# A change to a kernel

A Trainium2 kernel in raw Bass. Each change is traced through the code before it is run; then its result is given, and at the end why.

## The inputs

From the reference program:

~~~python
D_MODEL = 1024
BATCH = 1
SEQ = 512
DEPTH = 1
DEC_BATCH = 1
DEC_SEQ = 64
PAST_LEN = 256
CHUNK = 64
Q_BLOCK = 128
N_MEM = 256
FOX_HEADS = 8
FOX_HEAD_DIM = 64
FOX_WIDTH = FOX_HEADS * FOX_HEAD_DIM
MLA_HEADS = 8
MLA_NOPE_DIM = 64
MLA_ROPE_DIM = 32
MLA_V_DIM = 64
MLA_WIDTH = MLA_HEADS * MLA_V_DIM
MLA_Q_RANK = 384
MLA_KV_RANK = 256
MIX_WIDTH = FOX_WIDTH + MLA_WIDTH
MEM_HEADS = 4
MEM_HEAD_DIM = 128
MEM_WIDTH = MEM_HEADS * MEM_HEAD_DIM
D_FF = -(-8 * D_MODEL // (3 * 256)) * 256
ROPE_THETA = 10000.0
RMS_EPS = 1e-6
FORGET_BIAS_INIT = 3.0
FOX_SCALE = FOX_HEAD_DIM ** -0.5
MLA_SCALE = (MLA_NOPE_DIM + MLA_ROPE_DIM) ** -0.5
MEM_SCALE = MEM_HEAD_DIM ** -0.5
IN_SPLITS = (FOX_WIDTH, FOX_WIDTH, FOX_WIDTH, FOX_HEADS, MLA_Q_RANK, MLA_KV_RANK, MLA_ROPE_DIM)
IN_WIDTH = 3 * FOX_WIDTH + FOX_HEADS + MLA_Q_RANK + MLA_KV_RANK + MLA_ROPE_DIM
kernel_name = "hybrid_fox_mla_streaming_step"
~~~

The reference program's inputs, by name, type and shape:

~~~text
x_prompt: float32 [1, 512, 1024]
x_sample: float32 [1, 64, 1024]
mem_prompt: float32 [1, 256, 1024]
cache_fox_k: float32 [1, 1, 256, 8, 64]
cache_fox_v: float32 [1, 1, 256, 8, 64]
cache_fox_logf: float32 [1, 1, 256, 8]
cache_mla_ckv: float32 [1, 1, 256, 256]
cache_mla_kr: float32 [1, 1, 256, 32]
cache_mem_k: float32 [1, 1, 256, 4, 128]
cache_mem_v: float32 [1, 1, 256, 4, 128]
g_mix: float32 [1, 1024]
w_in: float32 [1, 1024, 2216]
b_f: float32 [1, 8]
g_cq: float32 [1, 384]
w_uq: float32 [1, 384, 768]
g_ckv: float32 [1, 256]
w_ukv: float32 [1, 256, 1024]
g_fox_out: float32 [1, 512]
g_mla_out: float32 [1, 512]
w_o: float32 [1, 1024, 1024]
g_mem_src: float32 [1, 1024]
w_mk: float32 [1, 1024, 512]
w_mv: float32 [1, 1024, 512]
g_mem: float32 [1, 1024]
w_mq: float32 [1, 1024, 512]
w_mo: float32 [1, 512, 1024]
g_ffn: float32 [1, 1024]
w_gate: float32 [1, 1024, 2816]
w_up: float32 [1, 1024, 2816]
w_down: float32 [1, 2816, 1024]
g_final: float32 [1024]
~~~

## The kernel

This version passes the check below. Parts that the changes do not touch are left out, as marked.

~~~python
from contextlib import ExitStack
import numpy as np
import concourse.bass as bass
from concourse import mybir
F32 = mybir.dt.float32
F32R = mybir.dt.float32r
BF16 = mybir.dt.bfloat16
ALU = mybir.AluOpType
ACT = mybir.ActivationFunctionType
AX = mybir.AxisListType.X
D = 1024
TP, TS = 512, 64
T = TP + TS
HT = T // 2
PAST = 256
NK = TP + PAST + TS
H, HD = 8, 64
QR, KVR, RD = 384, 256, 32
NM, MH, MD = 256, 4, 128
FF = 2816
KT = D // 128
FT = FF // 128
TT = 5
WB = 1024
SLOTS = 4
RAWS = 2
FOX_SCALE = HD ** -0.5
MLA_SCALE = (HD + RD) ** -0.5
MEM_SCALE = MD ** -0.5
EPS = 1e-6
BIG = 3.0e38
MASKED = -1.0e30
IN_W = 3 * H * HD + H + QR + KVR + RD
TAIL0 = 3 * H * HD
TAIL_W = IN_W - TAIL0
TG = TAIL_W // 2
B_QK = 0
B_V = B_QK + 8
B_TAIL = B_V + 4
B_UQ = B_TAIL + 8
B_UKV = B_UQ + 4
B_WO = B_UKV + 2
B_MKV = B_WO + 8
B_MQ = B_MKV + 8
B_MO = B_MQ + 4
B_FF = B_MO + 8
B_DOWN = B_FF + 2 * FT
B_END = B_DOWN + 32
DOWN_K = (6, 6, 5, 5)
C_ID, C_CAUSAL, C_CHUNK, C_TRI = 0, 128, 256, 384
C_ROPE = C_TRI + 512
C_COS = C_ROPE + T
C_SIN = C_COS + TT * 16
C_END = C_SIN + TT * 16
def tok(tt):
    return 128 if tt < 4 else TS
def build(nc, i_, o_, cum_dram):
    end = nc.sbuf_usable_end
    cursor = (nc.sbuf_base + 63) // 64 * 64
    def place(name, shape, dt, at):
        size = int(np.prod(shape[1:])) * (2 if dt == BF16 else 4)
        assert at + size <= end, (name, at, size, end)
        return nc.alloc_sbuf_tensor_at(name, list(shape), dt, offset=at), at + (size + 63) // 64 * 64
# ... lines 64 to 116 left out
    qh, c = place("qh", [128, 2, T], F32R, hbase)
    ql, c = place("ql", [128, 2, T], F32R, c)
    kh, c = place("kh", [128, 2, NK], F32R, c)
    kl, c = place("kl", [128, 2, NK], F32R, c)
    vh, c = place("vh", [128, 2, 7, 128], F32R, c)
# ... lines 122 to 135 left out
    qmh, c1 = place("qmh", [128, 2, T], F32R, vbase)
    qml, c1 = place("qml", [128, 2, T], F32R, c1)
    kmh, c1 = place("kmh", [128, 2, 512], F32R, c1)
    kml, c1 = place("kml", [128, 2, 512], F32R, c1)
    vmh, c1 = place("vmh", [128, 2, 4, 128], F32R, c1)
    vml, c1 = place("vml", [128, 2, 4, 128], F32R, c1)
# ... lines 142 to 152 left out
    with ExitStack() as ctx:
        ps = ctx.enter_context(nc.psum_tensor("ps", [128, 8, 512], F32))
        flat = ps[:, :, :].rearrange("p a b -> p (a b)")
        sems = {}
        def sem(name):
            if name not in sems:
                sems[name] = ctx.enter_context(nc.semaphore(name))
            return sems[name]
        def two(pair):
            return ps[:, 2 * pair:2 * pair + 2, 0:HT]
        def halves(ap):
            return ap.rearrange("p (a b) -> p a b", a=2)
        G_MIX, G_CQ, G_OUT, G_MEM, G_FFN, G_FIN, G_SRC = 0, 8, 11, 19, 27, 35, 43
        S_BF, S_SUM, S_NMAX, S_RINV, S_SS, S_CLF, S_EPS, S_WAIT = 0, 8, 13, 18, 24, 36, 60, 52
# ... lines 167 to 195 left out
        def dmas(b):
            return 7 if B_UQ <= b < B_UKV else 4 if B_UKV <= b < B_WO else 1
        def loaded(b):
            return 16 * sum(dmas(x) for x in range(b % RAWS, b + 1, RAWS))
        NORMS = dict(mix=8, fox=4, mla=4, mem=8, ffn=8, fin=8)
        sq0, acc0, nth = {}, {}, {}
        for k, name in enumerate(NORMS):
            before = list(NORMS.values())[:k]
            nth[name], sq0[name], acc0[name] = k, sum(before), sum(before) + k
        E_QK, E_UQ, E_UKV, E_WO, E_MQ, E_MO, E_DOWN = 0, 8, 16, 20, 28, 32, 40
        N_MIX, N_OUT, N_MEM, N_FFN = 0, 8, 16, 24
        def wv(b, lo, k, n):
            t = wlo if lo else whi
            return t[:, b % SLOTS, 0:k * n].rearrange("p (k n) -> p k n", k=k)
        class Attn:
            def __init__(self, name, heads):
                self.name, self.heads = name, heads
                self.mem = name == "mem"
                self.prep_a, self.prep_p = sem(f"{name}_prep_a"), sem(f"{name}_prep_p")
                self.qk = sem(f"{name}_qk")
                self.mx, self.ex = sem(f"{name}_mx"), sem(f"{name}_ex")
                self.ri, self.pn = sem(f"{name}_ri"), sem(f"{name}_pn")
                self.tr = sem(f"{name}_tr")
                self.pthi, self.ptlo = sem(f"{name}_pthi"), sem(f"{name}_ptlo")
                self.pv, self.oc, self.o = sem(f"{name}_pv"), sem(f"{name}_oc"), sem(f"{name}_o")
                if name == "fox":
                    self.pthi_t, self.ptlo_t, self.q, self.k, self.v, self.o0 = pthi_f, ptlo_f, qraw, kraw, vraw, 0
                if name == "mla":
                    self.pthi_t, self.ptlo_t, self.q, self.k, self.v, self.o0 = pthi_m, ptlo_m, qm, km, vm, 4
                if self.mem:
                    self.pthi_t, self.ptlo_t, self.q, self.k, self.v = mpth, mptl, mqT, mkT, memv
                self.p = mprobs if self.mem else probs
                self.sfree = self.mx if name == "fox" else self.ex
            def cols(self, u):
                if self.mem:
                    return NM
                return 128 * (u + 1) if u < 4 else PAST + TS
            def rows(self, u):
                return tok(u)
            def score(self, s):
                u = s % 5
                return ps[0:self.rows(u), s % 2, 0:self.cols(u)]
            def blocks(self, u):
                return 2 if self.mem else (u + 1 if u < 4 else 3)
            def turned(self, s):
                u = s % 5
                return ps[:, 3 + s % 2, 0:self.blocks(u) * 128].rearrange("p (b q) -> p b q", q=128)[:, :, 0:self.rows(u)]
            def kept(self, t, u):
                n = self.blocks(u)
                if self.mem:
                    if u == 4:
                        return t[:, 1024:1152].rearrange("p (b q) -> p b q", q=TS)
                    return t[:, 0:1024].rearrange("p (b q) -> p b q", q=512)[:, :, 128 * u:128 * u + 128]
                if u == 4:
                    return t[:, 13 * 128:13 * 128 + 192].rearrange("p (b q) -> p b q", q=TS)
                at, skip = (128, 256) if u == 3 else (128 * u, 0)
                return t[:, at:at + 384 * n].rearrange("p (b q) -> p b q", q=384)[:, :, skip:skip + 128]
        FOX, MLA, MEM = Attn("fox", H), Attn("mla", H), Attn("mem", MH)
        def need(eng, s, value, i=0, per=0):
            if isinstance(i, int):
                if value + per * i > 0:
                    eng.wait_ge(s, value + per * i)
            else:
                eng.wait_ge(s, i * per + value)
# ... lines 260 to 281 left out
        N_IN = len(first_loads)
        N_OUT_NAT, N_OUT_ALL = 8, 10
        block = ctx.enter_context(nc.Block())
        @block.tensor
        def _(pe):
            def product(out, b, pairs, start, stop):
                (lh, ll), (rh, rl) = pairs
                nc.tensor.matmul(out, lh, rh, start=start, stop=False)
                nc.tensor.matmul(out, ll, rh, start=False, stop=False)
                return nc.tensor.matmul(out, lh, rl, start=False, stop=stop)
            def a_block(b, kn, k0, xh, xl, pair, first, last, wait_k=None, weights=None):
                for k in range(kn):
                    if wait_k is not None:
                        pe.wait_ge(s_hlo, wait_k + k + 1)
                    for half in range(2):
                        cols = slice(half * HT, half * HT + HT)
                        w = (weights or (lambda lo, k: wv(b, lo, kn, 128)[:, k, :]))
                        mm = product(ps[:, 2 * pair + half, 0:HT], b, ((w(0, k), w(1, k)),
                                     (xh[:, k0 + k, cols], xl[:, k0 + k, cols])),
                                     first and k == 0, last and k == kn - 1)
                return mm
            def mean_square(name):
                pe.wait_ge(s_acc, acc0[name] + 1 + NORMS[name])
                for half in range(2):
                    mm = nc.tensor.matmul(ps[:, 6 + half, 0:HT], ones[:, :], sqacc[:, half * HT:half * HT + HT],
                                          start=True, stop=True)
                mm.then_inc(s_ms, 1)
            pe.wait_ge(s_in, 16 * N_IN)
            for j in range(KT):
# ... lines 311 to 316 left out
                mm.then_inc(s_tx, 1)
            def qk_body(i, first):
                for c in range(4):
                    b = B_QK + c
                    need(pe, w_lo, b + 1, i, 4)
                    need(pe, s_ev, E_QK + c - 1, i, 4)
                    a_block(b, KT, 0, hhi, hlo, c % 2, True, True,
                            N_MIX if first and c == 0 else None).then_inc(w_used, 1)
            pe.wait_ge(s_x, KT)
            mean_square("mix")
# ... lines 327 to 333 left out
            mm.then_inc(s_rt, 1)
            def b_block(b, kn, k0, width, banks, xh, xl, cols, first, last):
                for k in range(kn):
                    for tt, bank in enumerate(banks):
                        a, n = cols(tt)
                        mm = product(ps[0:n, bank, 0:width], b,
                                     ((xh[:, k0 + k, a:a + n], xl[:, k0 + k, a:a + n]),
                                      (wv(b, 0, kn, width)[:, k, :], wv(b, 1, kn, width)[:, k, :])),
                                     first and k == 0, last and k == kn - 1)
                return mm
# ... lines 344 to 380 left out
            for j in range(3):
                at = 1024 * ((j + 1) % 2)
                if j >= 1:
                    pe.wait_ge(s_tcev, j)
                for tt in range(TT):
                    n = tok(tt)
                    mm = nc.tensor.transpose(flat[:, at + 128 * tt:at + 128 * tt + n],
                                             nat[0:n, tt, H + 128 * j:H + 128 * j + 128], ident[0:n, 0:n])
                mm.then_inc(s_tc, 1)
            for j in range(3):
                at = 1024 * (j % 2)
                pe.wait_ge(s_tcev, 3 + j)
                c0, w = (H + QR + 128 * j, 128) if j < 2 else (H + QR + KVR, RD)
                for tt in range(4):
                    nc.tensor.transpose(flat[0:w, at + 128 * tt:at + 128 * tt + 128], nat[:, tt, c0:c0 + w], ident[:, :])
                for t in range(2):
                    cached = cckv[:, t, 128 * j:128 * j + 128] if j < 2 else ckr[:, t, :]
                    nc.tensor.transpose(flat[0:w, at + TP + 128 * t:at + TP + 128 * t + 128], cached, ident[:, :])
                nc.tensor.transpose(flat[0:w, at + TP + PAST:at + NK], nat[0:TS, 4, c0:c0 + w],
                                    ident[0:TS, 0:TS]).then_inc(s_tc, 1)
            def attention(A):
                h_all = A.heads
                def scores(i, s):
                    u, c = s % 5, s // 5
                    if u == 0:
                        need(pe, A.prep_a, c + 1, i, 2)
                        need(pe, A.prep_p, 3 * c + 3, i, 6)
                    need(pe, A.sfree, s - 1, i, 10)
                    out, nq = A.score(s), A.rows(u)
                    q = slice(128 * u, 128 * u + nq)
                    if A.mem:
                        ks = slice(0, 256) if u < 4 else slice(256, 512)
                        qt, kt = (qmh[:, c, q], qml[:, c, q]), (kmh[:, c, ks], kml[:, c, ks])
                        product(out, None, (qt, kt), True, True).then_inc(A.qk, 1)
                        return
                    ks = slice(0, A.cols(u)) if u < 4 else slice(TP, NK)
                    qt, kt = (qh[:, c, q], ql[:, c, q]), (kh[:, c, ks], kl[:, c, ks])
                    masked = A.name == "fox" or u < 4
                    mm = product(out, None, (qt, kt), True, not masked)
                    if masked:
                        n = nq
                        m = maskb[:, 0 if A.name == "fox" else 1, 0:n]
                        mm = nc.tensor.matmul(out[:, A.cols(u) - n:A.cols(u)], identb[:, 0:n], m, start=False, stop=True)
                    mm.then_inc(A.qk, 1)
                def turn(i, s):
                    u = s % 5
                    need(pe, A.pn, s + 1, i, 10)
                    need(pe, A.ptlo, s - 1, i, 10)
                    n = A.rows(u) if A.mem else 128
                    for kb in range(A.blocks(u)):
                        mm = nc.tensor.transpose(ps[:, 3 + s % 2, 128 * kb:128 * kb + n],
                                                 A.p[0:n, u, 128 * kb:128 * kb + 128], ident[0:n, 0:n])
                    mm.then_inc(A.tr, 1)
                def values(i, c):
                    need(pe, A.ptlo, 5 * c + 5, i, 10)
                    need(pe, A.o, c, i, 2)
                    hc = c % 2
                    for kb in range(2 if A.mem else 4):
                        for lo in range(2):
                            t = A.ptlo_t if lo else A.pthi_t
                            if A.mem:
                                rhs, out = t[:, 512 * kb:512 * kb + 512], ps[:, 5, 0:512]
                                nc.tensor.matmul(out, vmh[:, hc, kb, :], rhs, start=(kb == 0 and lo == 0), stop=(kb == 1 and lo == 1))
                                if lo == 0:
                                    nc.tensor.matmul(out, vml[:, hc, kb, :], rhs, start=False, stop=False)
                            else:
                                rhs, out = t[:, 512 * kb:512 * kb + 512 - 128 * kb], ps[:, 5, 128 * kb:512]
                                nc.tensor.matmul(out, vh[:, hc, kb, :], rhs, start=(kb == 0 and lo == 0), stop=(kb == 3 and lo == 1))
                    n = 2 if A.mem else 3
                    at = 1024 if A.mem else 13 * 128
                    for kb in range(n):
                        for lo in range(2):
                            t = A.ptlo_t if lo else A.pthi_t
                            rhs, out = t[:, at + TS * kb:at + TS * kb + TS], ps[:, 6, 0:TS]
                            v = vmh[:, hc, 2 + kb, :] if A.mem else vh[:, hc, 4 + kb, :]
                            mm = nc.tensor.matmul(out, v, rhs, start=(kb == 0 and lo == 0), stop=(kb == n - 1 and lo == 1))
                            if A.mem and lo == 0:
                                nc.tensor.matmul(out, vml[:, hc, 2 + kb, :], rhs, start=False, stop=False)
                    mm.then_inc(A.pv, 1)
                def pair(i, first):
                    for s in range(10):
                        scores(i, s)
                        if s % 5 == 2 and not (first and s == 2):
                            values(i, s // 5 - 1)
                        if not (first and s < 2):
                            turn(i, s - 2)
                pair(0, True)
                if h_all // 2 > 2:
                    with pe.Fori(1, h_all // 2 - 1) as i:
                        pair(i, False)
                pair(h_all // 2 - 1, False)
                turn(h_all // 2, -2)
                turn(h_all // 2, -1)
                values(h_all // 2, -1)
            pe.wait_ge(s_tcev, 7)
            attention(FOX)
            mean_square("fox")
            for j in range(4):
                pe.wait_ge(w_lo, B_UQ + j + 1)
                uq_n = 2 * j
                for c in range(2):
# ... lines 482 to 520 left out
            def a_loop(base, e0, n0, xh, xl, kn, iters):
                def body(i, first):
                    for c in range(4):
                        need(pe, w_lo, base + c + 1, i, 4)
                        need(pe, s_ev, e0 + c - 1, i, 4)
                        a_block(base + c, kn, 0, xh, xl, c % 2, True, True,
                                n0 if first and c == 0 else None).then_inc(w_used, 1)
                body(0, True)
                if iters > 1:
                    with pe.Fori(1, iters) as i:
                        body(i, False)
# ... lines 532 to 542 left out
            for w in range(2):
                for c in range(4):
# ... lines 545 to 548 left out
                    elif c == 0:
                        pe.wait_ge(s_std, nth["mem"] + 1)
                    b_block(b, 2, 2 * c, 512, (4 + 2 * w, 5 + 2 * w), memT_h, memT_l, tokens, c == 0, c == 3)\
                        .then_inc(w_used, 1)
# ... lines 553 to 565 left out
            mean_square("ffn")
            def ffn(i, first):
                for c in range(4):
                    need(pe, w_lo, B_FF + c + 1, i, 4)
                    if c % 2 == 0:
                        need(pe, s_gr, c // 2 - 1, i, 2)
                    else:
                        need(pe, s_hf, c // 2 - 1, i, 2)
                        if first and c == 3:
                            pe.wait_ge(s_std, nth["ffn"] + 1)
                    a_block(B_FF + c, KT, 0, hhi, hlo, c, True, True,
                            N_FFN if first and c == 0 else None).then_inc(w_used, 1)
            ffn(0, True)
            with pe.Fori(1, FT // 2) as i:
# ... lines 580 to 582 left out
            def down(i, c2):
                k0 = 0
                for c, kn in enumerate(DOWN_K):
                    need(pe, w_lo, B_DOWN + 4 * c2 + c + 1, i, 8)
                    if c == 0:
                        need(pe, s_ev, E_DOWN + c2 - 1, i, 2)
                    a_block(B_DOWN + c, kn, k0, hidhi, hidlo, c2, c == 0, c == 3).then_inc(w_used, 1)
                    k0 += kn
# ... lines 591 to 612 left out
        def _(act):
            copy = ACT.Copy
            def split(c, i=0, per=0):
                act.wait_ge(w_load[c % RAWS], loaded(c) + i * (16 * per // RAWS) if per else loaded(c))
                need(act, w_used, c - SLOTS + 1, i, per)
                nc.scalar.activation(whi[:, c % SLOTS, :], wraw[:, c % RAWS, :], copy).then_inc(w_hi, 1)
            outs = [0]
            def store(dst, src):
                outs[0] += 1
                act.dma_start(dst, src).then_inc(s_out, 16)
            def square(name, j, src, i=0, per=0):
                need(act, s_acc, acc0[name] + j, i, per)
                nc.scalar.activation(tmp2[:, j % 2, :], src, ACT.Square).then_inc(s_sq, 1)
            def std(name, n):
                act.wait_ge(s_ms, nth[name] + 1)
                act.wait_ge(s_const, 1)
                nc.scalar.activation(halves(rstd[:, :]), two(3), ACT.Sqrt, bias=small[:, S_EPS:S_EPS + 1],
                                     scale=1.0 / n).then_inc(s_std, 1)
            def operand(j, n0, src, gain):
                nc.scalar.activation(hhi[:, j, :], src[:, j, :], copy, scale=gains[:, gain + j:gain + j + 1])\
                    .then_inc(s_hhi, 1)
# ... lines 634 to 687 left out
            lf = ropt[:, 120:160].rearrange("p (t h) -> p t h", h=H)
            with nc.allow_non_contiguous_dma(reason="rows of 8"):
                store(o_["p_fox_logf"].rearrange("(t p) n -> p t n", p=128), lf[:, 0:4, :])
                store(o_["s_fox_logf"], lf[0:TS, 4, :])
# ... lines 692 to 694 left out
            for j in range(3):
                act.wait_ge(s_tc, 2 + j)
                at = 1024 * ((j + 1) % 2)
                nc.scalar.activation(cqT[:, j, :], flat[:, at:at + T], copy, scale=gains[:, G_CQ + j:G_CQ + j + 1])\
                    .then_inc(s_tcev, 1)
            for j in range(3):
                act.wait_ge(s_tc, 5 + j)
                at = 1024 * (j % 2)
                if j < 2:
                    nc.scalar.activation(ckvT[:, j, :], flat[:, at:at + NK], copy).then_inc(s_tcev, 1)
                else:
                    nc.scalar.activation(krT[0:RD, :], flat[0:RD, at:at + NK], copy)
                    nc.scalar.activation(krT[64:64 + RD, :], flat[0:RD, at:at + NK], copy).then_inc(s_tcev, 1)
            store(o_["p_mla_ckv"].rearrange("(t p) n -> p t n", p=128), nat[:, 0:4, H + QR:H + QR + KVR])
            store(o_["s_mla_ckv"], nat[0:TS, 4, H + QR:H + QR + KVR])
            store(o_["p_mla_kr"].rearrange("(t p) n -> p t n", p=128), nat[:, 0:4, H + QR + KVR:TAIL_W])
            store(o_["s_mla_kr"], nat[0:TS, 4, H + QR + KVR:TAIL_W])
            def attention(A):
                def prep(i, c):
                    p = c % 2
                    need(act, A.pv, c - 1, i, 2)
                    pair = i + c // 2
                    head = 2 * i + c
                    r = slice(64 * p, 64 * p + 64)
                    if A.mem:
                        nc.scalar.activation(qmh[:, p, :], A.q[:, head, :], copy)
                        nc.scalar.activation(kmh[:, p, :], A.k[:, head, :], copy)
                        nc.scalar.activation(vmh[:, p, :, :], A.v[:, :, bass.ts(head, 128)], copy).then_inc(A.prep_a, 1)
                        return
                    if A.name == "fox":
                        nc.scalar.activation(qh[r, p, :], A.q[r, pair, :], copy)
                    else:
                        nc.scalar.activation(qh[:, p, :], A.q[:, head, :], copy)
                    nc.scalar.activation(kh[r, p, :], A.k[r, pair, :], copy)
                    nc.scalar.activation(vh[:, p, :, 0:64], A.v[:, :, bass.ts(head, 64)], copy).then_inc(A.prep_a, 1)
                def expo(i, s):
                    u = s % 5
                    n, w = A.rows(u), A.cols(u)
                    need(act, A.mx, s + 1, i, 10)
                    if A.name != "fox":
                        need(act, A.tr, s - 4, i, 10)
                    src = A.p[0:n, u, 0:w] if A.name == "fox" else A.score(s)
                    nc.scalar.activation(A.p[0:n, u, 0:w], src, ACT.Exp, bias=small[0:n, S_NMAX + u:S_NMAX + u + 1],
                                         scale=-1.0 if A.name == "fox" else 1.0,
                                         accum_out=small[0:n, S_SUM + u:S_SUM + u + 1]).then_inc(A.ex, 1)
                def turned_hi(i, s):
                    u, c = s % 5, s // 5
                    need(act, A.tr, s + 1, i, 10)
                    if u == 0:
                        need(act, A.pv, c, i, 2)
                    nc.scalar.activation(A.kept(A.pthi_t, u), A.turned(s), copy).then_inc(A.pthi, 1)
                def out(i, c):
                    need(act, A.pv, c + 1, i, 2)
                    if A.mem:
                        nc.scalar.activation(mohi[:, 2 * i + c, :], flat[:, 5 * 512:5 * 512 + T], copy).then_inc(A.oc, 1)
                        return
                    need(act, A.o, c, i, 2)
                    nc.scalar.activation(osum[:, :], flat[64:128, 5 * 512:5 * 512 + T], copy).then_inc(A.oc, 1)
                def pair(i, first, last):
                    for s in range(10):
                        expo(i, s)
                        if not (first and s < 3):
                            turned_hi(i, s - 3)
                        if s % 5 == 3:
                            if not (first and s == 3):
                                out(i, s // 5 - 1)
                            if not (last and s == 8):
                                prep(i, s // 5 + 1)
                np_ = A.heads // 2
                prep(0, 0)
                pair(0, True, False)
                if np_ > 2:
                    with act.Fori(1, np_ - 1) as i:
                        pair(i, False, False)
                pair(np_ - 1, False, True)
                for s in (-3, -2, -1):
                    turned_hi(np_, s)
                out(np_, -1)
            act.wait_ge(s_out, 16 * N_OUT_NAT)
            assert outs[0] == N_OUT_NAT
            act.wait_ge(s_zero, 4)
            act.wait_ge(s_vz, 2)
            attention(FOX)
            act.wait_ge(s_acc, acc0["fox"] + 1)
            act.wait_ge(FOX.o, H)
            for j in range(4):
                square("fox", j, oT[:, j, :])
            std("fox", 512)
            for j in range(3):
                nc.scalar.activation(cqhi[:, j, :], cqT[:, j, :], copy).then_inc(s_chi, 1)
# ... lines 785 to 792 left out
            for g in range(2):
                for t in range(7):
                    act.wait_ge(s_mt, 6 * g + t + 1) if t < 6 else act.wait_ge(w_used, B_UKV + g + 1)
                    rows = 128 if t < 6 else TS
                    nc.scalar.activation(vm[0:rows, t, 256 * g:256 * g + 256], ps[0:rows, 4 + (7 * g + t) % 4, 0:256], copy)\
                        .then_inc(s_vmev, 1)
                split(B_UKV + 4 + g)
            act.wait_ge(s_zero, 6)
            act.wait_ge(s_vz, 3)
            nc.scalar.activation(kh[64:64 + RD, 0, :], krT[64:64 + RD, :], copy)
            nc.scalar.activation(kh[0:RD, 1, :], krT[0:RD, :], copy).then_inc(s_krp, 1)
            act.wait_ge(s_qrope, H)
            act.wait_ge(s_ev, E_UKV + 4)
# ... lines 806 to 819 left out
            def update(name, base, iters, squares=True):
                act.wait_ge(s_acc, acc0[name] + 1)
                with act.Fori(0, iters) as i:
                    for c in range(4):
                        need(act, s_ev, {"mem": E_WO, "ffn": E_MO}[name] + c + 1, i, 4)
                        need(act, s_acc, acc0[name] + c, i, 4)
                        nc.scalar.activation(tmp2[:, c % 2, :], xT[:, 4 * i + c, :], ACT.Square).then_inc(s_sq, 1)
                        split(base + 4 + c, i, 4)
# ... lines 828 to 876 left out
            def final_tile(i):
                nc.scalar.activation(yg[:, i, :], xT[:, i, :], copy, scale=gains[:, bass.ds(i + G_FIN, 1)])\
                    .then_inc(s_yg, 1)
# ... lines 880 to 901 left out
        def _(dve):
            v = nc.vector
            def f(ap):
                return ap.bitcast(F32)
            def start_norm(name):
                need(dve, s_ms, nth[name])
                v.memset(sqacc[:, :], 0.0).then_inc(s_acc, 1)
            def accumulate(name, j, i=0, per=0, slot=None):
                need(dve, s_sq, sq0[name] + j + 1, i, per)
                need(dve, s_acc, acc0[name] + 1 + j, i, per)
                v.tensor_tensor(sqacc[:, :], sqacc[:, :], tmp2[:, j % 2 if slot is None else slot, :], ALU.add)\
                    .then_inc(s_acc, 1)
            def reciprocal_std(name):
                dve.wait_ge(s_std, nth[name] + 1)
                v.reciprocal(rstd[:, :], rstd[:, :]).then_inc(s_rstd, 1)
                dve.wait_ge(s_rstd, nth[name] + 1)
            def operand_lo(j, n0, gain):
                dve.wait_ge(s_hhi, n0 + j + 1)
                v.scalar_tensor_tensor(hlo[:, j, :], xT[:, j, :], gains[:, gain + j:gain + j + 1], f(hhi[:, j, :]),
                                       ALU.mult, ALU.subtract).then_inc(s_hlo, 1)
            v.memset(ones[:, :], 1.0)
            v.memset(small[:, S_EPS:S_EPS + 1], EPS).then_inc(s_const, 1)
# ... lines 924 to 929 left out
            for j in range(8):
# ... lines 931 to 934 left out
                else:
# ... lines 936 to 938 left out
                    v.tensor_tensor(kraw[:, j - 4, TP + PAST:NK], ps[:, b + 1, rest:HT], rstd[:, TP:T], ALU.mult)\
                        .then_inc(s_ev, 1)
            def row_factors(bank, nth_):
                dve.wait_ge(s_rt, nth_)
                v.tensor_copy(rcol[:, 0:4], ps[:, bank, 0:128].rearrange("p (t c) -> p t c", c=32)[:, :, 0])
                v.tensor_copy(rcol[0:TS, 4:5], ps[0:TS, bank, 128:129]).then_inc(s_rcol, 1)
                dve.wait_ge(s_rcol, nth_)
            row_factors(7, 1)
# ... lines 947 to 969 left out
            dve.wait_ge(s_lnf, 2)
            v.tensor_tensor(ropt[:, 120:160], ropt[:, 80:120], ropt[:, 40:80], ALU.subtract).then_inc(s_logf, 1)
            dve.wait_ge(s_sstd, 2)
            v.reciprocal(small[:, S_SS:S_SS + 10], small[:, S_SS:S_SS + 10]).then_inc(s_srstd, 1)
# ... lines 974 to 996 left out
            def attention(A):
                def maxima(i, s):
                    u, c = s % 5, s // 5
                    n, w = A.rows(u), A.cols(u)
                    need(dve, A.qk, s + 1, i, 10)
                    nmax = small[0:n, S_NMAX + u:S_NMAX + u + 1]
                    if A.name == "fox":
                        if u == 0:
                            need(dve, s_nck[c], 16, i, 16)
                        need(dve, A.tr, s - 4, i, 10)
                        at = 0 if u < 4 else TP
                        if not isinstance(i, int):
                            v.memset(small[:, S_WAIT + u:S_WAIT + u + 1], 0.0)
                        v.tensor_tensor_reduce(A.p[0:n, u, 0:w], A.score(s), nck[0:n, c, at:at + w], -1.0, BIG,
                                               ALU.add, ALU.min, nmax).then_inc(A.mx, 1)
                    else:
                        need(dve, A.ex, s - 4, i, 10)
                        v.tensor_reduce(nmax, A.score(s), AX, ALU.max, negate=True).then_inc(A.mx, 1)
                def normalise(i, s):
                    u = s % 5
                    n, w = A.rows(u), A.cols(u)
                    need(dve, A.ex, s + 1, i, 10)
                    rinv = small[0:n, S_RINV + u:S_RINV + u + 1]
                    v.reciprocal(rinv, small[0:n, S_SUM + u:S_SUM + u + 1]).then_inc(A.ri, 1)
                    need(dve, A.ri, s + 1, i, 10)
                    p = A.p[0:n, u, 0:w]
                    v.tensor_scalar(p, p, rinv, None, ALU.mult).then_inc(A.pn, 1)
                def turned_lo(i, s):
                    u = s % 5
                    need(dve, A.pthi, s + 1, i, 10)
                    v.tensor_tensor(A.kept(A.ptlo_t, u), A.turned(s), f(A.kept(A.pthi_t, u)), ALU.subtract)\
                        .then_inc(A.ptlo, 1)
                def out(i, c):
                    need(dve, A.oc, c + 1, i, 2)
                    o = flat[:, 5 * 512:5 * 512 + T]
                    if A.mem:
                        v.tensor_tensor(molo[:, 2 * i + c, :], o, f(mohi[:, 2 * i + c, :]), ALU.subtract).then_inc(A.o, 1)
                        return
                    p = c % 2
                    v.tensor_tensor(oT[64 * p:64 * p + 64, A.o0 + (i - 1 if c < 0 else i), :], o[0:64], osum[:, :], ALU.add)\
                        .then_inc(A.o, 1)
                def pair(i, first):
                    for s in range(10):
                        maxima(i, s)
                        if not (first and s < 1):
                            normalise(i, s - 1)
                        if not (first and s < 3):
                            turned_lo(i, s - 3)
                        if s % 5 == 3 and not (first and s == 3):
                            out(i, s // 5 - 1)
                np_ = A.heads // 2
                pair(0, True)
                if np_ > 2:
                    with dve.Fori(1, np_ - 1) as i:
                        pair(i, False)
                pair(np_ - 1, False)
                normalise(np_, -1)
                for s in (-3, -2, -1):
                    turned_lo(np_, s)
                out(np_, -1)
                dve.wait_ge(A.o, A.heads)
            def group_norm(name, o0):
                start_norm(name)
                for j in range(4):
                    accumulate(name, j)
                reciprocal_std(name)
                for j in range(4):
                    v.scalar_tensor_tensor(oT[:, o0 + j, :], oT[:, o0 + j, :], gains[:, G_OUT + o0 + j:G_OUT + o0 + j + 1],
                                           rstd[:, :], ALU.mult, ALU.mult).then_inc(s_onorm, 1)
            dve.wait_ge(s_out, 16 * N_OUT_NAT)
            attention(FOX)
            start_norm("fox")
            for j in range(4):
                accumulate("fox", j)
            for j in range(3):
                dve.wait_ge(s_chi, j + 1)
                v.tensor_tensor(cqlo[:, j, :], cqT[:, j, :], f(cqhi[:, j, :]), ALU.subtract).then_inc(s_clo, 1)
            for j in range(2):
                dve.wait_ge(s_chi, 3 + j + 1)
                v.tensor_tensor(ckvlo[:, j, :], ckvT[:, j, :], f(ckvhi[:, j, :]), ALU.subtract).then_inc(s_clo, 1)
            for n in range(8):
                dve.wait_ge(s_qcp, n + 1)
                r0 = 64 if n % 2 == 0 else 0
                a, b = slice(r0, r0 + 32), slice(r0 + 32, r0 + 64)
                pr = two(n % 2)
                v.tensor_tensor(halves(tmp2[a, 1, :]), pr[b], halves(rope[b, :]), ALU.mult)
# ... lines 1083 to 1096 left out
            for j in range(KT):
                dve.wait_ge(s_hhi, N_OUT + j + 1)
                v.tensor_tensor(hlo[:, j, :], oT[:, j, :], f(hhi[:, j, :]), ALU.subtract).then_inc(s_hlo, 1)
            def update(name, base):
                start_norm(name)
                with dve.Fori(0, 2) as i:
                    for c in range(4):
                        need(dve, w_used, base + c + 1, i, 4)
                        x = xT[:, 4 * i + c, :]
                        v.tensor_tensor(halves(x), two(c % 2), halves(x), ALU.add).then_inc(s_ev, 1)
                        accumulate(name, c, i, 4)
# ... lines 1108 to 1110 left out
            for kt in range(KT):
                dve.wait_ge(s_mth, kt + 1)
                at = 512 * (kt % 4) + 256 * (kt // 4)
                v.scalar_tensor_tensor(memT_l[:, kt, :], flat[:, at:at + NM], gains[:, G_SRC + kt:G_SRC + kt + 1],
                                       f(memT_h[:, kt, :]), ALU.mult, ALU.subtract).then_inc(s_mtl, 1)
            for j in range(KT):
                operand_lo(j, N_MEM, G_MEM)
# ... lines 1118 to 1133 left out
            with dve.Fori(0, FT // 2) as i:
                for t in range(2):
# ... lines 1136 to 1144 left out
                    need(dve, s_hidhi, t + 1, i, 2)
                    v.tensor_tensor(hidlo[:, 2 * i + t, :], tmp2[:, 1, :], f(hidhi[:, 2 * i + t, :]), ALU.subtract)\
                        .then_inc(s_hidlo, 1)
            start_norm("fin")
            def last_update(i, c):
                need(dve, w_used, B_DOWN + 4 * c + 4, i, 8)
                x = xT[:, 2 * i + c, :]
                v.tensor_tensor(halves(x), two(c), halves(x), ALU.add).then_inc(s_ev, 1)
                accumulate("fin", c, i, 2, slot=0)
# ... lines 1154 to 1159 left out
        def _(pool):
            g = nc.gpsimd
            def rest(c, i=0, per=0):
                need(pool, w_hi, c + 1, i, per)
                g.tensor_tensor(wlo[:, c % SLOTS, :], wraw[:, c % RAWS, :], whi[:, c % SLOTS, :].bitcast(F32),
                                ALU.subtract).then_inc(w_lo, 1)
            def rests(first, count):
                with pool.Fori(0, count // 4) as i:
                    for c in range(4):
                        rest(first + c, i, 4)
            def preps(A):
                def prep(i, p):
                    def own(step):
                        need(pool, A.prep_p, 3 * p + step, i, 6)
                    own(0)
                    need(pool, A.prep_a, p + 1, i, 2)
                    r = slice(64 * p, 64 * p + 64)
                    head = 2 * i + p
                    if A.mem:
                        g.tensor_tensor(qml[:, p, :], A.q[:, head, :], qmh[:, p, :].bitcast(F32), ALU.subtract)\
                            .then_inc(A.prep_p, 1)
                        own(1)
                        g.tensor_tensor(kml[:, p, :], A.k[:, head, :], kmh[:, p, :].bitcast(F32), ALU.subtract)\
                            .then_inc(A.prep_p, 1)
                        own(2)
                        g.tensor_tensor(vml[:, p, :, :], A.v[:, :, bass.ts(head, 128)], vmh[:, p, :, :].bitcast(F32),
                                        ALU.subtract).then_inc(A.prep_p, 1)
                        return
                    rq = r if A.name == "fox" else slice(0, 128)
                    q = A.q[rq, i if A.name == "fox" else head, :]
                    g.tensor_tensor(ql[rq, p, :], q, qh[rq, p, :].bitcast(F32), ALU.subtract).then_inc(A.prep_p, 1)
                    own(1)
                    g.tensor_tensor(kl[r, p, :], A.k[r, i, :], kh[r, p, :].bitcast(F32), ALU.subtract)\
                        .then_inc(A.prep_p, 1)
                    own(2)
                    g.tensor_tensor(vh[:, p, :, 64:128], A.v[:, :, bass.ts(head, 64)], vh[:, p, :, 0:64].bitcast(F32),
                                    ALU.subtract).then_inc(A.prep_p, 1)
                for p in range(2):
                    prep(0, p)
                with pool.Fori(1, A.heads // 2) as i:
                    for p in range(2):
                        prep(i, p)
            rests(0, B_UKV)
            pool.wait_ge(w_used, B_UQ)
            for t in (qh, ql, kh, kl):
                g.memset(t[:, :, :].bitcast(F32), 0.0).then_inc(s_zero, 1)
            preps(FOX)
            for b in range(B_UKV, B_WO + 4):
                rest(b)
            pool.wait_ge(w_used, B_WO)
            for t in (kh, kl):
                g.memset(t[:, :, :].bitcast(F32), 0.0).then_inc(s_zero, 1)
            pool.wait_ge(s_krp, 1)
            g.tensor_tensor(kl[64:64 + RD, 0, :], krT[64:64 + RD, :], kh[64:64 + RD, 0, :].bitcast(F32), ALU.subtract)\
                .then_inc(s_krl, 1)
            pool.wait_ge(s_krl, 1)
            g.tensor_tensor(kl[0:RD, 1, :], krT[0:RD, :], kh[0:RD, 1, :].bitcast(F32), ALU.subtract)\
                .then_inc(s_krl, 1)
            pool.wait_ge(s_krl, 2)
            preps(MLA)
            rests(B_WO + 4, B_MO + 4 - (B_WO + 4))
# ... lines 1221 to 1223 left out
        def _(sp):
            def slot(c, k=None, n=None):
                r = wraw[:, c % RAWS, 0:k * n]
                return r.rearrange("p (k n) -> p k n", k=k)
            def load(c, src, i=0, per=0):
                need(sp, w_lo, c - RAWS + 1, i, per)
                k, n = src.shape[0] // 128, src.shape[1]
                sp.dma_start(slot(c, k, n), src.rearrange("(k p) n -> p k n", p=128)).then_inc(w_load[c % RAWS], 16)
            for dst, src in first_loads[0:3]:
                sp.dma_start(dst, src).then_inc(s_in, 16)
            with nc.allow_non_contiguous_dma(reason="gains onto partitions"):
                for dst, src in first_loads[3:]:
                    sp.dma_start(dst, src).then_inc(s_in, 16)
            def columns(w, first, last, base):
                for i0 in ([0] if first == 0 else []):
                    for c in range(4):
                        load(base + c, w[:, 128 * c:128 * c + 128])
                with sp.Fori(max(first, 1), last) as i:
                    for c in range(4):
                        load(base + c, w[:, bass.ds(512 * i + 128 * c, 128)], i, 4)
            def rows(w, c0, width, base):
                for c in range(4):
                    load(base + c, w[256 * c:256 * c + 256, c0:c0 + width])
# ... lines 1247 to 1319 left out
def kernel(x_prompt, x_sample, mem_prompt, cache_fox_k, cache_fox_v, cache_fox_logf, cache_mla_ckv, cache_mla_kr,
# ... lines 1321 to 1330 left out
    rows = dict(x_prompt=TP, x_sample=TS, mem_prompt=NM, cache_fox_k=PAST, cache_fox_v=PAST, cache_fox_logf=PAST,
                cache_mla_ckv=PAST, cache_mla_kr=PAST, cache_mem_k=NM, cache_mem_v=NM, b_f=1, g_ckv=1, w_in=D, w_uq=QR,
                w_ukv=KVR, w_o=D, w_mk=D, w_mv=D, w_mq=D, w_mo=MH * MD, w_gate=D, w_up=D, w_down=FF)
# ... lines 1334 to 1340 left out
    i_ = {k: nc.dram_tensor(k, a.shape, F32, kind="ExternalInput").ap() for k, a in ins.items()}
    o_ = {k: nc.dram_tensor("out_" + k, shape, F32, kind="ExternalOutput").ap() for k, shape in outs.items()}
    cum = nc.dram_tensor("gate_sums", (H, NK), F32, kind="Internal").ap()
# ... lines 1344 to 1355 left out
~~~

## The check

Each version is built for the chip and then run in the instruction-level simulator with its race detector on. The run must end, and the outputs must be finite and agree with the reference within bounds. A version can fail by a data race, a semaphore race, a deadlock, NaN or inf, wrong values, a read of memory that it has not written, or a refusal by the build. The simulator fills memory that was never written with NaN and refuses most reads of bytes that still belong to an earlier tile.

## Change 1, to the kernel above

~~~diff
--- before.py
+++ after.py
@@ -207,11 +207,13 @@
         def wv(b, lo, k, n):
             t = wlo if lo else whi
             return t[:, b % SLOTS, 0:k * n].rearrange("p (k n) -> p k n", k=k)
+        SCORE_BANK, TURN_BANK = (0, 1, 2, 0, 1), (3, 4, 7, 3, 4)
         class Attn:
             def __init__(self, name, heads):
                 self.name, self.heads = name, heads
                 self.mem = name == "mem"
                 self.prep_a, self.prep_p = sem(f"{name}_prep_a"), sem(f"{name}_prep_p")
+                self.prep_va, self.prep_vp = sem(f"{name}_prep_va"), sem(f"{name}_prep_vp")
                 self.qk = sem(f"{name}_qk")
                 self.mx, self.ex = sem(f"{name}_mx"), sem(f"{name}_ex")
                 self.ri, self.pn = sem(f"{name}_ri"), sem(f"{name}_pn")
@@ -232,14 +234,16 @@
                 return 128 * (u + 1) if u < 4 else PAST + TS
             def rows(self, u):
                 return tok(u)
+            def before(self, s):
+                return s + 1 - (2, 2, 5, 3, 3)[s % 5]
             def score(self, s):
                 u = s % 5
-                return ps[0:self.rows(u), s % 2, 0:self.cols(u)]
+                return ps[0:self.rows(u), SCORE_BANK[u], 0:self.cols(u)]
             def blocks(self, u):
                 return 2 if self.mem else (u + 1 if u < 4 else 3)
             def turned(self, s):
                 u = s % 5
-                return ps[:, 3 + s % 2, 0:self.blocks(u) * 128].rearrange("p (b q) -> p b q", q=128)[:, :, 0:self.rows(u)]
+                return ps[:, TURN_BANK[u], 0:self.blocks(u) * 128].rearrange("p (b q) -> p b q", q=128)[:, :, 0:self.rows(u)]
             def kept(self, t, u):
                 n = self.blocks(u)
                 if self.mem:
@@ -404,8 +408,8 @@
                     u, c = s % 5, s // 5
                     if u == 0:
                         need(pe, A.prep_a, c + 1, i, 2)
-                        need(pe, A.prep_p, 3 * c + 3, i, 6)
-                    need(pe, A.sfree, s - 1, i, 10)
+                        need(pe, A.prep_p, 2 * c + 2, i, 4)
+                    need(pe, A.sfree, A.before(s), i, 10)
                     out, nq = A.score(s), A.rows(u)
                     q = slice(128 * u, 128 * u + nq)
                     if A.mem:
@@ -425,14 +429,16 @@
                 def turn(i, s):
                     u = s % 5
                     need(pe, A.pn, s + 1, i, 10)
-                    need(pe, A.ptlo, s - 1, i, 10)
+                    need(pe, A.ptlo, A.before(s), i, 10)
                     n = A.rows(u) if A.mem else 128
                     for kb in range(A.blocks(u)):
-                        mm = nc.tensor.transpose(ps[:, 3 + s % 2, 128 * kb:128 * kb + n],
+                        mm = nc.tensor.transpose(ps[:, TURN_BANK[u], 128 * kb:128 * kb + n],
                                                  A.p[0:n, u, 128 * kb:128 * kb + 128], ident[0:n, 0:n])
                     mm.then_inc(A.tr, 1)
                 def values(i, c):
                     need(pe, A.ptlo, 5 * c + 5, i, 10)
+                    need(pe, A.prep_va, c + 1, i, 2)
+                    need(pe, A.prep_vp, c + 1, i, 2)
                     need(pe, A.o, c, i, 2)
                     hc = c % 2
                     for kb in range(2 if A.mem else 4):
@@ -460,15 +466,16 @@
                 def pair(i, first):
                     for s in range(10):
                         scores(i, s)
-                        if s % 5 == 2 and not (first and s == 2):
+                        if not (first and s < 3):
+                            turn(i, s - 3)
+                        if s % 5 == 4 and not (first and s == 4):
                             values(i, s // 5 - 1)
-                        if not (first and s < 2):
-                            turn(i, s - 2)
                 pair(0, True)
                 if h_all // 2 > 2:
                     with pe.Fori(1, h_all // 2 - 1) as i:
                         pair(i, False)
                 pair(h_all // 2 - 1, False)
+                turn(h_all // 2, -3)
                 turn(h_all // 2, -2)
                 turn(h_all // 2, -1)
                 values(h_all // 2, -1)
@@ -712,21 +719,26 @@
             def attention(A):
                 def prep(i, c):
                     p = c % 2
-                    need(act, A.pv, c - 1, i, 2)
+                    need(act, A.qk, 5 * c - 5, i, 10)
                     pair = i + c // 2
                     head = 2 * i + c
                     r = slice(64 * p, 64 * p + 64)
                     if A.mem:
                         nc.scalar.activation(qmh[:, p, :], A.q[:, head, :], copy)
-                        nc.scalar.activation(kmh[:, p, :], A.k[:, head, :], copy)
-                        nc.scalar.activation(vmh[:, p, :, :], A.v[:, :, bass.ts(head, 128)], copy).then_inc(A.prep_a, 1)
+                        nc.scalar.activation(kmh[:, p, :], A.k[:, head, :], copy).then_inc(A.prep_a, 1)
                         return
                     if A.name == "fox":
                         nc.scalar.activation(qh[r, p, :], A.q[r, pair, :], copy)
                     else:
                         nc.scalar.activation(qh[:, p, :], A.q[:, head, :], copy)
-                    nc.scalar.activation(kh[r, p, :], A.k[r, pair, :], copy)
-                    nc.scalar.activation(vh[:, p, :, 0:64], A.v[:, :, bass.ts(head, 64)], copy).then_inc(A.prep_a, 1)
+                    nc.scalar.activation(kh[r, p, :], A.k[r, pair, :], copy).then_inc(A.prep_a, 1)
+                def prep_v(i, c):
+                    p, head = c % 2, 2 * i + c
+                    need(act, A.pv, c - 1, i, 2)
+                    if A.mem:
+                        nc.scalar.activation(vmh[:, p, :, :], A.v[:, :, bass.ts(head, 128)], copy).then_inc(A.prep_va, 1)
+                    else:
+                        nc.scalar.activation(vh[:, p, :, 0:64], A.v[:, :, bass.ts(head, 64)], copy).then_inc(A.prep_va, 1)
                 def expo(i, s):
                     u = s % 5
                     n, w = A.rows(u), A.cols(u)
@@ -752,22 +764,25 @@
                     nc.scalar.activation(osum[:, :], flat[64:128, 5 * 512:5 * 512 + T], copy).then_inc(A.oc, 1)
                 def pair(i, first, last):
                     for s in range(10):
+                        if not (first and s < 4):
+                            turned_hi(i, s - 4)
                         expo(i, s)
-                        if not (first and s < 3):
-                            turned_hi(i, s - 3)
-                        if s % 5 == 3:
-                            if not (first and s == 3):
+                        if s % 5 == 0 and not (last and s == 5):
+                            prep(i, s // 5 + 1)
+                        if s % 5 == 4:
+                            if not (first and s == 4):
                                 out(i, s // 5 - 1)
-                            if not (last and s == 8):
-                                prep(i, s // 5 + 1)
+                            if not (last and s == 9):
+                                prep_v(i, s // 5 + 1)
                 np_ = A.heads // 2
                 prep(0, 0)
+                prep_v(0, 0)
                 pair(0, True, False)
                 if np_ > 2:
                     with act.Fori(1, np_ - 1) as i:
                         pair(i, False, False)
                 pair(np_ - 1, False, True)
-                for s in (-3, -2, -1):
+                for s in (-4, -3, -2, -1):
                     turned_hi(np_, s)
                 out(np_, -1)
             act.wait_ge(s_out, 16 * N_OUT_NAT)
@@ -1037,12 +1052,12 @@
                         .then_inc(A.o, 1)
                 def pair(i, first):
                     for s in range(10):
+                        if not (first and s < 4):
+                            turned_lo(i, s - 4)
                         maxima(i, s)
                         if not (first and s < 1):
                             normalise(i, s - 1)
-                        if not (first and s < 3):
-                            turned_lo(i, s - 3)
-                        if s % 5 == 3 and not (first and s == 3):
+                        if s % 5 == 4 and not (first and s == 4):
                             out(i, s // 5 - 1)
                 np_ = A.heads // 2
                 pair(0, True)
@@ -1051,7 +1066,7 @@
                         pair(i, False)
                 pair(np_ - 1, False)
                 normalise(np_, -1)
-                for s in (-3, -2, -1):
+                for s in (-4, -3, -2, -1):
                     turned_lo(np_, s)
                 out(np_, -1)
                 dve.wait_ge(A.o, A.heads)
@@ -1169,31 +1184,24 @@
                         rest(first + c, i, 4)
             def preps(A):
                 def prep(i, p):
-                    def own(step):
-                        need(pool, A.prep_p, 3 * p + step, i, 6)
-                    own(0)
-                    need(pool, A.prep_a, p + 1, i, 2)
                     r = slice(64 * p, 64 * p + 64)
                     head = 2 * i + p
                     if A.mem:
-                        g.tensor_tensor(qml[:, p, :], A.q[:, head, :], qmh[:, p, :].bitcast(F32), ALU.subtract)\
-                            .then_inc(A.prep_p, 1)
-                        own(1)
-                        g.tensor_tensor(kml[:, p, :], A.k[:, head, :], kmh[:, p, :].bitcast(F32), ALU.subtract)\
-                            .then_inc(A.prep_p, 1)
-                        own(2)
-                        g.tensor_tensor(vml[:, p, :, :], A.v[:, :, bass.ts(head, 128)], vmh[:, p, :, :].bitcast(F32),
-                                        ALU.subtract).then_inc(A.prep_p, 1)
-                        return
-                    rq = r if A.name == "fox" else slice(0, 128)
-                    q = A.q[rq, i if A.name == "fox" else head, :]
-                    g.tensor_tensor(ql[rq, p, :], q, qh[rq, p, :].bitcast(F32), ALU.subtract).then_inc(A.prep_p, 1)
-                    own(1)
-                    g.tensor_tensor(kl[r, p, :], A.k[r, i, :], kh[r, p, :].bitcast(F32), ALU.subtract)\
-                        .then_inc(A.prep_p, 1)
-                    own(2)
-                    g.tensor_tensor(vh[:, p, :, 64:128], A.v[:, :, bass.ts(head, 64)], vh[:, p, :, 0:64].bitcast(F32),
-                                    ALU.subtract).then_inc(A.prep_p, 1)
+                        q, k = (qml[:, p, :], A.q[:, head, :], qmh[:, p, :]), (kml[:, p, :], A.k[:, head, :], kmh[:, p, :])
+                        vl, vv, vhi = vml[:, p, :, :], A.v[:, :, bass.ts(head, 128)], vmh[:, p, :, :]
+                    else:
+                        rq = r if A.name == "fox" else slice(0, 128)
+                        q = (ql[rq, p, :], A.q[rq, i if A.name == "fox" else head, :], qh[rq, p, :])
+                        k = (kl[r, p, :], A.k[r, i, :], kh[r, p, :])
+                        vl, vv, vhi = vh[:, p, :, 64:128], A.v[:, :, bass.ts(head, 64)], vh[:, p, :, 0:64]
+                    need(pool, A.prep_vp, p, i, 2)
+                    need(pool, A.prep_a, p + 1, i, 2)
+                    g.tensor_tensor(q[0], q[1], q[2].bitcast(F32), ALU.subtract).then_inc(A.prep_p, 1)
+                    need(pool, A.prep_p, 2 * p + 1, i, 4)
+                    g.tensor_tensor(k[0], k[1], k[2].bitcast(F32), ALU.subtract).then_inc(A.prep_p, 1)
+                    need(pool, A.prep_p, 2 * p + 2, i, 4)
+                    need(pool, A.prep_va, p + 1, i, 2)
+                    g.tensor_tensor(vl, vv, vhi.bitcast(F32), ALU.subtract).then_inc(A.prep_vp, 1)
                 for p in range(2):
                     prep(0, p)
                 with pool.Fori(1, A.heads // 2) as i:
~~~

### Trace

1. The hunks in order.
 - `SCORE_BANK = (0,1,2,0,1)` and `TURN_BANK = (3,4,7,3,4)` are added, so PSUM banks 2 and 7 become new.
 - `prep_va` and `prep_vp` add six semaphores.
 - `before(s)` is added; `score` and `turned` index by `u` instead of `s % 2`.
 - PE: `prep_p` counts 2 per head, the `sfree` and `ptlo` waits use `before`, `values` gains two waits, `turn` lags by 3, and `values` moves to `s % 5 == 4`.
 - ACT: `prep` is split into q/k and `prep_v`, `turned_hi` lags by 4 and precedes `expo`, and `out` moves.
 - DVE: `turned_lo` lags by 4, and `out` moves.
 - Pool: q, k and v subtracts are rewritten with the new counts.

2. Does `before` name the last user of each bank? Bank 0 is used by s = 0, 3, 5, 8, 10; bank 1 by 1, 4, 6, 9; bank 2 by 2, 7. The distances for u = 0..4 are 2, 2, 5, 3, 3. `s + 1 - (2,2,5,3,3)[s % 5]` is the count after the previous user. For s=5 it gives 4, so `expo(3)` or `maxima(3)` is done. For s=7 it gives 3, so s=2 is done. TURN_BANK has the same pattern. A negative s works: `turn(i,-3)` has u=2 and value -7, plus 10i; at i=1 this is 3, meaning s=2 is done, and s=7 is the one being turned. Correct.

3. Do two engines meet in a bank? In fox only DVE reads scores, and `sfree` is `mx`. In mla and mem ACT also reads, and `ex` follows `mx`. For turned tiles `ptlo` follows `pthi`, so both readers are covered. The Trainium skill (PSUM page) asks for guarding by bank and quadrant. `values` writes 5 and 6, and `out` reads `flat[5*512:5*512+576]`, also 5 and 6. Bank 7 is separate; each tile spans at most 512 columns.

4. Are banks 2 and 7 free when each attention begins?
 - Fox: `pe.wait_ge(s_tcev, 7)` covers the transposes at columns 1024 onward (banks 2 and 3). Bank 7 is first written by `turn(0,2)`, which waits for `pn` 3, from DVE after `row_factors` and after its wait on the mix std.
 - After fox: `mean_square("fox")` writes 6 and 7 after `s_acc` counts issued past DVE's whole attention, with `A.o` at 8.
 - Mla: bank 2 is first written after `prep_a` 1. ACT reaches that only after `s_qrope` H and `s_ev` E_UKV+4. Bank 7 was read by ACT's `s_vmev` copies, before that same `prep_a`.
 - Mem: bank 2 belongs to pair 1 of the `MQ` products. ACT's waits before mem's `prep(0,0)` are left out. The printed count E_MO = E_MQ + 4 suggests whole-phase waits, but the line is unseen. Bank 7 from memory V has the further chain through `pn` 3.

5. May ACT's earlier `prep` overwrite q/k? At step 0, `prep(i,1)` waits `qk >= 10i`, so head 2i-1, the last user of slot 1, is fully scored. At step 5, `prep(i,2)` waits `10i+5`, so head 2i is scored. Pool's reads of `qh`/`kh` also need to be over: PE's scores of that head waited for `prep_p` 2c+2, so `qk` carries it. Pool writes `ql`/`kl` only after `prep_a`. The fox rows `r` and the mla rope rows in `kh` are disjoint from the k rows per slot, and `s_zero` and `s_vz` are waited for before the first prep. Closed.

6. V: `prep_v(i,1)` at step 4 waits `pv >= 2i`; `prep_v(i,2)` at step 9 waits `2i+1`. Those are heads 2i-1 and 2i, the previous owners of the slots. `values` waited for `prep_vp`, so Pool's reading of `vh`/`vmh` is over too. Values for head 0 at step 9 wait for `prep_va` 1 and `prep_vp` 1. At the end, `values(h_all//2,-1)` waits for `heads` of each; the ACT count is one from `prep_v(0,0)`, plus one at each step 4 and 9 except the last 9, which is 2·np. Good.

7. Pool counts: head p of pair i waits `prep_vp >= 2i+p`, then `prep_p >= 4i+2p+1`, then `4i+2p+2`. Each is exactly the number issued so far. PE waits `4i+2c+2`. Only Pool increments these, only ACT increments `prep_a` and `prep_va`, so no wait is met by a different engine's increment. Operands are SBUF, as before, so GpSimd stays away from PSUM.

8. Deadlock? At PE step s: `scores(s)` needs at latest `expo(s-2)`; `turn(s-3)` needs `normalise(s-3)`, DVE step s-2, and at worst `turned_lo(s-5)`, DVE step s-1's first instruction. That needs `turned_hi(s-5)`, ACT step s-1's first instruction, and `turn(s-5)` at PE step s-2. No cycle.
 Step 4: ACT's `turned_hi(i,0)` waits `pv >= 2i`, from `values(i,-1)` at PE step 4. PE first does `scores(4)` (needs `expo(1)`) and `turn(1)` (needs `normalise(1)` and `ptlo` of s=-1, DVE step 3). `values` needs that same `ptlo`, and `o >= 2i-1`, from DVE's previous step 9. None needs ACT step 4. ACT `out` and `prep_v` then find `pv` at 2i, and DVE `out` follows `oc`.
 Step 9 is alike: `turned_hi(5)` needs `pv >= 2i+1` from `values(i,0)`, which needs `ptlo` 10i+5, meaning `turned_lo(4)` at DVE step 8.
 Does Pool block? q/k of head 2 follow v of head 1, whose `prep_va` comes at ACT step 4, and `prep_a` for head 2 at step 5. PE needs them at the next step 0. No cycle.

9. Ends: first pair skips three turns on PE and four turned copies on ACT and DVE. The tail has turns -3..-1 and copies -4..-1. Totals are 5 per head. DVE does `normalise(np_,-1)` before its tail copies, which PE's `turn(-1)` needs. With mem's np_=2 the Fori is skipped on all three and Pool's Fori(1,2) runs once. `prep` runs at 0 and 5, except the last 5, plus once before: 2·np. Fine.

10. Reused SBUF. `probs[u]`: fox `maxima(s)` waits `tr >= s-4`, and mla/mem `expo` does the same; PE has performed `turn(s-5)` at step s-2. `S_NMAX` is protected by `tr` or `ex`; `S_SUM` is rewritten after `mx`, which follows the earlier normalise in DVE's FIFO, and that normalise's `pn` was seen by the turn behind `tr`. `pthi_t` is protected at u=0 by `pv`; later tiles follow on ACT. `osum` waits `A.o`, unchanged. `oT` index: `out(i,-1)` goes to row i-1, upper half; `out(i,0)` to row i, lower half.

11. Left-out users of the renamed counts: a hidden wait on the old `prep_p` total would hang, but no printed line has one. Six semaphores against the 256 on the core, of which some are reserved, is small, though the full total cannot be formed.

12. Weighing: no fault follows from printed lines. The riskiest new access is PE's `scores` into bank 2 at the start of mem, whose ordering lies in left-out lines. In steady state it is closed by `need(pe, A.sfree, A.before(s), i, 10)`. The forecast is a pass.

Verdict before the run: it passes the check (chance of passing: 85 in 100).

### Result

The version passed the check.

## Why change 1 passed

A near version failed with a data race:

~~~text
PsumBankConflict: PSUM bank conflict (core 0): DVE READ(ps) and the earlier PE WRITE(ps) both use PSUM bank 1, partitions 0-31, and nothing orders them: the earlier instruction is PE instruction #874 and engine DVE is only synchronized with PE instructions through #866.
Prior Instruction I-1073 :  PE Matmult out=[dt.float32@ps_set+896:[[4096, 128], [1, 128]]] in=[dt.bfloat16@maskb_90_set:[[256, 128], [1, 128]], dt.bfloat16@identb_91_set:[[128, 128], [1, 128]]] start_tensor_calc=False stop_tensor_calc=True tile_size=(128, 128) tile_position=(0, 0)  update:S[fox_qk]++1
[cut]
~~~

From that version to this one (the hunks that bear on the fault; 3 others are left out):

~~~diff
--- before.py
+++ after.py
@@ -208,4 +208,5 @@
             t = wlo if lo else whi
             return t[:, b % SLOTS, 0:k * n].rearrange("p (k n) -> p k n", k=k)
+        SCORE_BANK, TURN_BANK = (0, 1, 2, 0, 1), (3, 4, 7, 3, 4)
         class Attn:
             def __init__(self, name, heads):
@@ -234,19 +235,14 @@
             def rows(self, u):
                 return tok(u)
-            def place(self, u, first, wide):
-                bank = first[{3: 0, 0: 1, 2: 1, 1: 2, 4: 2}[u]]
-                return bank, {0: 0, 1: 0, 3: 0, 2: 256 if self.mem else 128, 4: 256 if self.mem else wide}[u]
             def before(self, s):
-                return s - {0: 4, 1: 1, 2: 4, 3: 4, 4: 2}[s % 5] if not self.mem else s - 4
+                return s + 1 - (2, 2, 5, 3, 3)[s % 5]
             def score(self, s):
                 u = s % 5
-                bank, at = self.place(u, (0, 1, 2), 192)
-                return ps[0:self.rows(u), bank, at:at + self.cols(u)]
+                return ps[0:self.rows(u), SCORE_BANK[u], 0:self.cols(u)]
             def blocks(self, u):
                 return 2 if self.mem else (u + 1 if u < 4 else 3)
             def turned(self, s):
                 u = s % 5
-                bank, at = self.place(u, (3, 4, 7), 128)
-                return ps[:, bank, at:at + self.blocks(u) * 128].rearrange("p (b q) -> p b q", q=128)[:, :, 0:self.rows(u)]
+                return ps[:, TURN_BANK[u], 0:self.blocks(u) * 128].rearrange("p (b q) -> p b q", q=128)[:, :, 0:self.rows(u)]
             def kept(self, t, u):
                 n = self.blocks(u)
~~~

The easiest place to break is the gap between the engine that last read a score bank and the PE's next write to it. `SCORE_BANK = (0, 1, 2, 0, 1)` puts one tile at a time in a bank. `need(pe, A.sfree, A.before(s), i, 10)` with `s + 1 - (2, 2, 5, 3, 3)[s % 5]` waits for exactly the tile that used that bank last: s = 3 waits for 1, s = 4 for 2, s = 7 for 3.

The near version's `place` put u = 0 and u = 2 side by side in bank 1, and its `before` returned s - 4 for u = 2, so s = 2 waited for nothing. The message's write at `ps_set+896` is 512 + 384. That is bank 1, column 128 + 256, the mask matmul of u = 2, updating `fox_qk`.

Each fox score issues three product matmuls and one mask matmul. If #866 ends s = 0, #874 ends s = 2. The read is therefore likely `maxima` of s = 0, which had waited only for `qk` 1. The columns are disjoint, but the bank is one.

The deciding rule is in the PSUM skill page (two engines must not meet in a bank and quadrant, whatever the columns) and in the message.

On a chip. No chip run of this version is shown, and a pass in the simulator leaves that open.

The trace in hindsight. The forecast was right. Steps 2 and 3 decided it: the bank users, the distances and the negative index all recount correctly, and `sfree` and `ptlo` cover the readers. The waits in steps 5 to 8 also recount correctly.

One false statement is in step 5: "The fox rows `r` ... are disjoint from the k rows per slot". In fox, q and k both use rows `r` = 64p to 64p+63, in separate tensors. Only mla's rope rows are disjoint from the k rows, and the `qk` wait protects both tensors.

Step 4 on bank 2 before mem rested on left-out lines and on the E_MO count, and step 11 on unseen users of `prep_p`. The pass settles both doubts for the simulator.

To carry over. When attention tiles are remapped to PSUM banks, list the users of each bank in issue order and check that each write's wait counts past the last reader of any tile in that bank, disjoint columns included.
